# A change to a kernel

A Trainium2 kernel in Tile. Each change is traced through the code before it is run; then its result is given, and at the end why.

## The inputs

From the reference program:

~~~python
D_MODEL = 1024
BATCH = 1
SEQ = 256
DEPTH = 2
MLA_HEADS = 4
MLA_NOPE = 128
MLA_ROPE = 64
MLA_V = 128
MLA_Q_RANK = 384
MLA_KV_RANK = 256
ROPE_THETA = 10000.0
DIFF_HEADS = 4
DIFF_QK = 64
DIFF_V = 2 * DIFF_QK
MIX_WIDTH = MLA_HEADS * MLA_V + DIFF_HEADS * DIFF_V
IN_SIZES = (MLA_Q_RANK, MLA_KV_RANK, MLA_ROPE,
            DIFF_HEADS * 2 * DIFF_QK, DIFF_HEADS * 2 * DIFF_QK, DIFF_HEADS * DIFF_V)
IN_COLS = MLA_Q_RANK + MLA_KV_RANK + MLA_ROPE + 3 * DIFF_HEADS * 2 * DIFF_QK
NUM_BUCKETS = 32
MAX_DISTANCE = 128
D_FF_DENSE = 2816
N_EXPERTS = 8
TOP_K = 2
D_FF_EXPERT = 3584
N_DENSE = (DEPTH + 1) // 2
N_MOE = DEPTH // 2
DN_ALPHA = (2 * DEPTH) ** 0.25
DN_BETA = (8 * DEPTH) ** -0.25
BLOCK_Q = 128
kernel_name = "hybrid_mla_diffattn_deepnorm_moe"
_drawn_inputs = setup_inputs
def setup_inputs(seed: int = 0) -> dict:
    key = jax.random.key(seed)
    ks = jax.random.split(key, 24)
    def nrm(k, shape, scale):
        return jax.random.normal(k, shape, jnp.float32) * scale
    col_scale = jnp.concatenate([jnp.ones((IN_COLS - DIFF_HEADS * DIFF_V,), jnp.float32),
                                 jnp.full((DIFF_HEADS * DIFF_V,), DN_BETA, jnp.float32)])
    return {
        "x": nrm(ks[0], (BATCH, SEQ, D_MODEL), 1.0),
        "rel_bias": nrm(ks[1], (NUM_BUCKETS, DIFF_HEADS), 0.5),
        "w_in": nrm(ks[2], (DEPTH, D_MODEL, IN_COLS), D_MODEL ** -0.5) * col_scale,
        "mla_q_norm": 1.0 + nrm(ks[3], (DEPTH, MLA_Q_RANK), 0.02),
        "mla_kv_norm": 1.0 + nrm(ks[4], (DEPTH, MLA_KV_RANK), 0.02),
        "mla_w_uq": nrm(ks[5], (DEPTH, MLA_Q_RANK, MLA_HEADS * (MLA_NOPE + MLA_ROPE)), MLA_Q_RANK ** -0.5),
        "mla_w_uk": nrm(ks[6], (DEPTH, MLA_KV_RANK, MLA_HEADS * MLA_NOPE), MLA_KV_RANK ** -0.5),
        "mla_w_uv": nrm(ks[7], (DEPTH, MLA_KV_RANK, MLA_HEADS * MLA_V), MLA_KV_RANK ** -0.5 * DN_BETA),
        "diff_lambda": nrm(ks[8], (DEPTH, 4, DIFF_QK), 0.1),
        "diff_norm": 1.0 + nrm(ks[9], (DEPTH, DIFF_V), 0.02),
        "w_o": nrm(ks[10], (DEPTH, MIX_WIDTH, D_MODEL), MIX_WIDTH ** -0.5 * DN_BETA),
        "ln1_g": 1.0 + nrm(ks[11], (DEPTH, D_MODEL), 0.02),
        "ln1_b": nrm(ks[12], (DEPTH, D_MODEL), 0.02),
        "ln2_g": 1.0 + nrm(ks[13], (DEPTH, D_MODEL), 0.02),
        "ln2_b": nrm(ks[14], (DEPTH, D_MODEL), 0.02),
        "ffn_w_gate": nrm(ks[15], (N_DENSE, D_MODEL, D_FF_DENSE), D_MODEL ** -0.5 * DN_BETA),
        "ffn_w_up": nrm(ks[16], (N_DENSE, D_MODEL, D_FF_DENSE), D_MODEL ** -0.5 * DN_BETA),
        "ffn_w_down": nrm(ks[17], (N_DENSE, D_FF_DENSE, D_MODEL), D_FF_DENSE ** -0.5 * DN_BETA),
        "moe_router": nrm(ks[18], (N_MOE, D_MODEL, N_EXPERTS), D_MODEL ** -0.5),
        "moe_w_gate": nrm(ks[19], (N_MOE, N_EXPERTS, D_MODEL, D_FF_EXPERT), D_MODEL ** -0.5 * DN_BETA),
        "moe_w_up": nrm(ks[20], (N_MOE, N_EXPERTS, D_MODEL, D_FF_EXPERT), D_MODEL ** -0.5 * DN_BETA),
        "moe_w_down": nrm(ks[21], (N_MOE, N_EXPERTS, D_FF_EXPERT, D_MODEL), D_FF_EXPERT ** -0.5 * DN_BETA),
    }
def setup_inputs(seed=0):
    import zlib
    import numpy as np
    out = dict(_drawn_inputs(seed))
    spreads = {}
    factors = {'mla_q_norm': 8.0, 'mla_kv_norm': 8.0, 'diff_lambda': 4.604, 'diff_norm': 8.0}
    for name, (base, spread) in spreads.items():
        noise = np.random.default_rng([zlib.crc32(name.encode()), seed]).standard_normal(out[name].shape)
        drawn = base * np.exp(spread * noise) if base else spread * noise
        out[name] = __import__('jax').numpy.asarray(drawn.astype(out[name].dtype))
    for name, factor in factors.items():
        out[name] = (out[name] * factor).astype(out[name].dtype)
    return out
~~~

## The kernel

This version passes the check below. Parts that the changes do not touch are left out, as marked.

~~~python
import math
from contextlib import ExitStack, nullcontext
import numpy as np
import concourse.bass as bass
import concourse.bacc as bacc
import concourse.tile as tile
from concourse import mybir
from concourse.bass_utils import run_bass_kernel_spmd
from concourse.masks import make_identity
F32 = mybir.dt.float32
F32R = mybir.dt.float32r
BF16 = mybir.dt.bfloat16
I32 = mybir.dt.int32
# ... lines 14 to 16 left out
PSUM = bass.MemoryType.PSUM
DRAM = bass.MemoryType.DRAM
P = 128
S = 256
D = 1024
KD = D // P
DEPTH = 2
HEADS = 4
NOPE, ROPE = 128, 64
QR, KVR = 384, 256
FF = 2816
E = 8
# ... lines 29 to 34 stand in the diff
NEG = -1.0e30
C_KV, C_KR, C_DQ, C_DK, C_DV = 384, 640, 704, 1216, 1728
_INS = ['x', 'rel_bias', 'w_in', 'mla_q_norm', 'mla_kv_norm', 'mla_w_uq', 'mla_w_uk', 'mla_w_uv',
        'diff_lambda', 'diff_norm', 'w_o', 'ln1_g', 'ln1_b', 'ln2_g', 'ln2_b',
        'ffn_w_gate', 'ffn_w_up', 'ffn_w_down', 'moe_router', 'moe_w_gate', 'moe_w_up', 'moe_w_down']
def constants():
    f = np.float32
    inv = (f(1.0) / (f(10000.0) ** (np.arange(0, ROPE, 2, dtype=f) / f(ROPE)))).astype(f)
# ... lines 43 to 45 left out
    half = NBUCKET // 2
    nf = np.maximum(n, 1).astype(f)
    large = half + (np.log(nf / f(half)) / f(math.log(MAXDIST / half)) * f(NBUCKET - half)).astype(np.int32)
    bucket = np.where(n < half, n, np.minimum(large, NBUCKET - 1))
    onehot = np.zeros((NBUCKET + 1, 2 * S), f)
    for i in range(2 * S):
        if i < S:
            onehot[bucket[S - 1 - i], i] = 1.0
        else:
            onehot[NBUCKET, i] = NEG
    return {'c_rope': rope, 'c_bucket': onehot}
def bcast(ap, n=P):
    return bass.AP(tensor=ap.tensor, offset=ap.offset, ap=[[0, n]] + [list(d) for d in ap.ap])
class Route:
    def __init__(self, nc, a, pool, n_experts):
        self.nc, self.pool, self.n = nc, pool, n_experts
        gp, dve = nc.gpsimd, nc.vector
        self.rt = pool.tile([P, KD, E], F32, name="rt")
        self.rt_dram = a['moe_router'][0].rearrange("(k p) e -> p k e", p=P)
# ... lines 65 to 73 stand in the diff
        nc, gp, self.tmp = self.nc, self.nc.gpsimd, tmp
        dve, act, pe = nc.vector, nc.scalar, nc.tensor
        self.tri = tmp.tile([P, 2, P], BF16, name="tri")
        gp.memset(self.tri, 1.0)
        gp.affine_select(out=self.tri[:, 0], in_=self.tri[:, 0], compare_op=ALU.is_gt, fill=0.0, base=0,
                         pattern=[[1, P]], channel_multiplier=-1)
        self.low = tmp.tile([P, E, E], F32, name="low")
        gp.memset(self.low, 1.0)
        gp.affine_select(out=self.low, in_=self.low, compare_op=ALU.is_gt, fill=0.0, base=0,
                         pattern=[[1, E], [-1, E]], channel_multiplier=0)
        rh = tmp.tile([P, KD, E], F32R, name="rth")
        rl = tmp.tile([P, KD, E], F32R, name="rtl")
        act.activation(rh, self.rt, AF.Copy)
        dve.tensor_sub(rl, self.rt, rh.bitcast(F32))
        ps = ps_pool.tile([P, 512], F32, name="tr")
# ... lines 89 to 93 left out
        lt = tmp.tile([E, S], F32, name="lt")
        dve.tensor_copy(lt, ps[:E, :S])
        tp = ps_pool.tile([P, 512], F32, name="tr")
# ... lines 97 to 100 left out
    def choose(self):
# ... lines 102 to 105 left out
        self.maskf = pool.tile([P, 2, E], F32, name="maskf")
        self.maskb = pool.tile([P, 2, E], BF16, name="maskb")
        for t in range(2):
            lj = lg[:, t].unsqueeze(1).to_broadcast([P, E, E])
            li = lg[:, t].unsqueeze(2).to_broadcast([P, E, E])
            dve.tensor_tensor(cmp[:, t], lj, li, ALU.is_gt)
            dve.tensor_tensor(eq[:, t], lj, li, ALU.is_equal)
            dve.tensor_mul(eq[:, t], eq[:, t], self.low)
            dve.tensor_add(cmp[:, t], cmp[:, t], eq[:, t])
        dve.tensor_reduce(rank.rearrange("p t e -> p (t e)"), cmp.rearrange("p t i j -> p (t i) j"),
                          axis=AX.X, op=ALU.add)
        dve.tensor_scalar(self.maskb, rank, 1.5, None, op0=ALU.is_lt)
        dve.tensor_scalar(self.maskf, rank, 1.5, None, op0=ALU.is_lt)
    def places(self, ps_pool):
        nc, pool, tri, maskb, lg = self.nc, self.pool, self.tri, self.maskb, self.lg
        dve, act, pe = nc.vector, nc.scalar, nc.tensor
        ps = ps_pool.tile([P, 512], F32, name="tr")
        pe.matmul(ps[:, 0:E], tri[:, 0], maskb[:, 0], start=True, stop=True)
        pe.matmul(ps[:, E:2 * E], tri[:, 1], maskb[:, 0], start=True, stop=False)
        pe.matmul(ps[:, E:2 * E], tri[:, 0], maskb[:, 1], start=False, stop=True)
        pe.matmul(ps[:, 2 * E:3 * E], tri[:, 1], maskb[:, 0], start=True, stop=False)
# ... lines 127 to 134 stand in the diff
        for t in range(2):
            act.activation(gate[:, t], lg[:, t], AF.Exp, bias=nv[:, t:t + 1])
        dve.tensor_mul(gate, gate, self.maskf)
        dve.tensor_reduce(nv[:, 2:], gate, axis=AX.X, op=ALU.add)
# ... lines 139 to 151 stand in the diff
    raw = ctx.enter_context(tc.tile_pool(name="raw", bufs=RAW))
    dram = ctx.enter_context(tc.tile_pool(name="dram", bufs=1, space=DRAM))
    ident = const.tile([P, P], F32, name="ident")
    make_identity(nc, ident)
    neghalf = const.tile([P, 8], F32, name="neghalf")
    pool.memset(neghalf, -0.5)
    x_sb = const.tile([P, 2, D], F32, name="x_sb")
    def load(ap, src):
        sync.dma_start(ap, src)
        return ap
    def piece(src, parts=1):
        k, n = src.shape[1], src.shape[2]
        t = raw.tile([P, 4096], F32, name="piece")
        v = t[:, :k * n].rearrange("p (a b) -> p a b", b=n)
        for i in range(parts):
            ks = slice(i * k // parts, (i + 1) * k // parts)
            load(v[:, ks], src[:, ks])
        return v
    def rows(ap):
        return ap.rearrange("(k p) f -> p k f", p=P)
    ps_acc = ctx.enter_context(tc.tile_pool(name="ps_acc", bufs=4, space=PSUM))
    ps_mm = ctx.enter_context(tc.tile_pool(name="ps_mm", bufs=2, space=PSUM))
    ps_tr = ctx.enter_context(tc.tile_pool(name="ps_tr", bufs=2, space=PSUM))
    hd = const.tile([P, 2, 512], F32, name="hd")
    route = Route(nc, a, const, n_experts)
    attn = ExitStack()
    units = attn.enter_context(tc.tile_pool(name="units", bufs=1))
    pre = attn.enter_context(tc.tile_pool(name="pre", bufs=1))
    edge = ctx.enter_context(tc.tile_pool(name="edge", bufs=1, side="right"))
    with tc.tile_pool(name="split", bufs=4, side="right") as sp, \
            tc.tile_pool(name="work", bufs=1, side="right") as wk:
# ... lines 183 to 196 left out
        pool.affine_select(out=mask[:, P:], in_=mask[:, P:], compare_op=ALU.is_ge, fill=NEG, base=0,
                           pattern=[[-1, P]], channel_multiplier=1)
# ... lines 199 to 208 left out
            tabp = ps_tr.tile([P, 512], F32, name="tr")
# ... lines 210 to 218 left out
        def bias_flipped(shifted):
            flip = pre.tile([P, P], F32, name="do")
            pool.memset(flip, 0.0)
            pool.affine_select(out=flip, in_=flip, compare_op=ALU.not_equal, fill=1.0, base=1 - P,
                               pattern=[[1, P]], channel_multiplier=1)
            for hp in range(2):
                fl = ps_tr.tile([P, 512], F32, name="tr")
# ... lines 226 to 230 left out
            lv = lamp.rearrange("p l (c two) d -> p (l c) two d", two=2)
# ... lines 232 to 240 left out
        def split_into(h, lo, src, after=None):
            hi = act.activation(h, src, AF.Copy)
            with tc.issue_after(after.ins) if after else nullcontext():
                return hi, dve.tensor_sub(lo, src, h.bitcast(F32))
        def split(src, after=None):
            k, n = src.shape[1], src.shape[2]
            h = sp.tile([P, 1024], F32R, name="wh")
            lo = sp.tile([P, 1024], F32R, name="wl")
            hv = h[:, :k * n].rearrange("p (a b) -> p a b", b=n)
            lv = lo[:, :k * n].rearrange("p (a b) -> p a b", b=n)
            split_into(hv, lv, src, after or (norm[-1] if norm else None))
            return hv, lv
        def edge_halves():
            e = edge.tile([P, 2048], F32, name="half")
            return e[:, :D], e[:, D:]
        def early_split(src, parts):
            pair = [p_.rearrange("p (a b) -> p a b", b=src.shape[2]).bitcast(F32R) for p_ in parts]
            split_into(*pair, src)
            return pair
        UNITS = ["qT", "kT", "v", "L0", "L1a", "L1b", "cq", "rk"]
        def unit(name):
            return units.tile([P, 1024], F32, name=name)
        def split_units(srcs):
            out_ = []
            for i, src in enumerate(srcs):
                pair = [unit(UNITS[2 * i + j])[:, :].rearrange("p (a b) -> p a b", b=src.shape[2]).bitcast(F32R)
# ... lines 267 to 270 left out
        def mm3(ps, lt, rt, start, stop):
            pe.matmul(ps, lt[1], rt[0], start=start, stop=False)
            pe.matmul(ps, lt[0], rt[0], start=False, stop=False)
            pe.matmul(ps, lt[0], rt[1], start=False, stop=stop)
        def products(parts):
            for ps, lt, rt, start, stop in parts:
                pe.matmul(ps, lt[0], rt[0], start=start, stop=False)
                pe.matmul(ps, lt[0], rt[1], start=False, stop=False)
            for ps, lt, rt, start, stop in parts:
                pe.matmul(ps, lt[1], rt[0], start=False, stop=stop)
        def at(pair, *idx):
            return tuple(p[idx] for p in pair)
        ALL = slice(None)
# ... lines 284 to 307 left out
            mv = wk.tile([P, 2], F32, name="mv", bufs=2)
            rs = wk.tile([P, 1], F32, name="rs", bufs=2)
# ... lines 310 to 321 left out
                ps = ps_mm.tile([P, 512], F32, name="mm")
# ... lines 323 to 327 left out
            pss = [ps_acc.tile([P, 512], F32, name="acc") for _ in range(2)]
# ... lines 329 to 336 left out
        def bank(i):
            return ps_acc.tile([P, 512], F32, name="acc") if i // 2 % 2 else ps_mm.tile([P, 512], F32, name="mm")
# ... lines 339 to 343 left out
        def mixer(l, begin):
# ... lines 345 to 360 left out
            ps = [ps_mm.tile([P, 512], F32, name="mm") for _ in range(2)]
# ... lines 362 to 419 left out
                    tp = ps_tr.tile([P, 512], F32, name="tr")
# ... lines 421 to 429 left out
                tp = ps_tr.tile([P, 512], F32, name="tr")
# ... lines 431 to 437 left out
                    tp = ps_tr.tile([P, 512], F32, name="tr")
# ... lines 439 to 501 left out
                ps = ps_acc.tile([P, 512], F32, name="acc")
# ... lines 503 to 507 left out
                tp = ps_tr.tile([P, 512], F32, name="tr")
# ... lines 509 to 519 left out
                ps = ps_acc.tile([P, 512], F32, name="acc")
# ... lines 521 to 526 left out
                ps = ps_acc.tile([P, 512], F32, name="acc")
# ... lines 528 to 542 left out
                tp = ps_tr.tile([P, 512], F32, name="tr")
# ... lines 544 to 554 left out
                pss = [ps_mm.tile([P, 512], F32, name="mm") for _ in range(2)]
# ... lines 556 to 574 left out
            pss = [[ps_acc.tile([P, 512], F32, name="acc") for _ in range(2)] for _ in range(2)]
            def latent_values(i):
                ps = ps_mm.tile([P, 512], F32, name="mm")
                for h in range(HEADS):
                    hs = slice(h * P, (h + 1) * P)
# ... lines 580 to 594 left out
            def finish(t):
                norm.append(layer_norm(t, gb, pss[t]))
                to_xT(t)
            return finish
        def dense_ffn(l, begin):
# ... lines 600 to 604 left out
            for c0, cn in chunks:
# ... lines 606 to 608 left out
                hT = [pre.tile([P, 2, 4, P], F32, name=f"aT{j}").bitcast(F32R) for j in range(2)]
                if c0 == 0:
                    w = split_units([p_[:, k:k + 4] for p_ in pc for k in (0, 4)])
                    pst = [[p_.tile([P, 512], F32, name=n) for _ in range(2)] for p_, n in ((ps_mm, "mm"), (ps_acc, "acc"))]
# ... lines 613 to 622 left out
                        tp = ps_tr.tile([P, 512], F32, name="tr")
# ... lines 624 to 626 left out
                    pss = [[ps_acc.tile([P, 512], F32, name="acc") for _ in range(2)] for _ in range(2)]
                else:
                    for j in range(cn):
                        ps = ps_mm.tile([P, 512], F32, name="mm")
# ... lines 631 to 648 left out
            def finish(t):
                norm.append(layer_norm(t, gb, pss[t]))
                to_xT(t)
# ... lines 652 to 658 left out
        gate = ExitStack()
        units = gate.enter_context(tc.tile_pool(name="gate", bufs=1))
        tmp = gate.enter_context(tc.tile_pool(name="route", bufs=1))
# ... lines 662 to 664 left out
        w0[0] = split_units([w0[0][:, k:k + 2] for k in range(0, KD, 2)])
        begin(0)
        w0[1] = [split(w0[1][:, k:k + 2]) for k in range(0, KD, 2)]
        def first_chunk(t, m):
            products([(ps[t][m], at(xT, ALL, t, k), at(w0[m][k // 2], ALL, k % 2), k == 0, k == KD - 1)
                      for k in range(KD)])
        def first_hidden(t):
            act.activation(hd[:, t], ps[t][0], AF.Silu)
            dve.tensor_mul(hd[:, t], hd[:, t], ps[t][1])
        ps = [[p_.tile([P, 512], F32, name=n) for _ in range(2)] for p_, n in ((ps_mm, "mm"), (ps_acc, "acc"))]
        begin(1)
        for m in range(2):
            first_chunk(0, m)
        first_hidden(0)
        first_chunk(1, 0)
# ... lines 680 to 686 stand in the diff
        raw3 = ctx.enter_context(tc.tile_pool(name="raw3", bufs=2))
    moe(ctx, nc, tc, a, out, (raw, raw2, raw3, edge), x_sb, hd, route, ident, neghalf, (ps_acc, ps_mm, ps_tr), n_experts)
def moe(ctx, nc, tc, a, out, raws, x_sb, hd, route, ident, neghalf, psums, n_experts):
    sync, act, dve, pool, pe = nc.sync, nc.scalar, nc.vector, nc.gpsimd, nc.tensor
# ... lines 691 to 1003 stand in the diff
                    dve.bn_stats(st[:, hf], z[t][hf])
                dve.bn_aggr(mv, st)
                dve.tensor_scalar(mv[:, 1:2], mv[:, 1:2], 1e-5, None, op0=ALU.add)
            else:
                for hf in range(2):
                    act.activation(hd[:, hf], z[t][hf], AF.Copy, scale=-1.0 / (32 * D), accum_out=sums[:, hf:hf + 1])
                act.activation(sums[:, 2:3], sums[:, 0:1], AF.Identity, bias=sums[:, 1:2])
                act.activation(mv[:, 0:1], sums[:, 2:3], AF.Copy, scale=-32.0)
                for hf in range(2):
                    act.activation(hd[:, hf], z[t][hf], AF.Square, scale=1.0 / 32, bias=sums[:, 2:3],
                                   accum_out=sums[:, 4 + hf:5 + hf])
                pool.tensor_tensor(mv[:, 1:2], sums[:, 4:5], sums[:, 5:6], ALU.add)
                pool.tensor_scalar(mv[:, 1:2], mv[:, 1:2], 1e-5, None, op0=ALU.add)
            pool.tensor_tensor(rs, mv[:, 1:2], neghalf[:, :1], ALU.pow)
            for hf in range(2):
                v = acc[:, t, HS[hf]]
# ... lines 1020 to 1044 stand in the diff
    given = {name: np.ascontiguousarray(inputs[name]) for name in _INS}
    for name, v in {**given, **constants()}.items():
        arrays[f"in_{name}_dram"] = v
        aps[name] = nc.dram_tensor(f"in_{name}_dram", v.shape, mybir.dt.from_np(v.dtype), kind="ExternalInput").ap()
    out = nc.dram_tensor("out_0_dram", (1, S, D), F32, kind="ExternalOutput").ap()
    with tile.TileContext(nc) as tc, ExitStack() as ctx:
        body(ctx, nc, tc, aps, out)
    r = run_bass_kernel_spmd(nc, [arrays], core_ids=[0])
    return r.results[0]["out_0_dram"]
~~~

## The check

Each version is built for the chip and then run in the instruction-level simulator with its race detector on. The run must end, and the outputs must be finite and agree with the reference within bounds. A version can fail by a data race, a semaphore race, a deadlock, NaN or inf, wrong values, a read of memory that it has not written, or a refusal by the build. The simulator fills memory that was never written with NaN and refuses most reads of bytes that still belong to an earlier tile. Tile gives a tile its slot at its first write; tiles of one tag take their slots in the order in which the code first writes them, while other ready work may be reordered; a deadlock over slots is found when the kernel is built. The race detector takes semaphore waits and drains, with what follows from them, as order. Queue order serves between TensorE's matmuls and transposes, except in the row-tile case below; on another engine it does not order a compute instruction's write after an earlier compute instruction's read, whatever the distance. It also counts as data races, when nothing orders them, two engines on one PSUM bank and 32-partition quadrant, reads included; two matmuls from different row tiles of one tiling mode into one bank and quadrant; and two Pool instructions in which different Q7 cores both read or both write the same 16 partitions, the cores being counted from each operand's start partition. A wait on an engine's compute instruction covers its earlier compute instructions. Most reads of SBUF or PSUM bytes last written under another tensor's name are refused, padding included.

## Change 1, to the kernel above

~~~diff
--- before.py
+++ after.py
@@ -29,6 +29,7 @@
 FE = 3584
 RAW, RAW2 = 4, 2
 ORDER = [3, 4, 1, 0, 5, 6, 7, 2]
+BOUNDS = [32, 64, 96, 128, 160]
 NBUCKET = 32
 MAXDIST = 128
 ALPHA = (2 * DEPTH) ** 0.25
@@ -65,9 +66,6 @@
         self.iota = pool.tile([P, S], F32, name="iota")
         gp.iota(self.iota, pattern=[[1, S]], base=0, channel_multiplier=0, allow_small_or_imprecise_dtypes=True)
         self.oh = pool.tile([P, 2, P], F32, name="oh")
-        self.iota4 = pool.tile([P, 4, 32], F32, name="iota4")
-        gp.iota(self.iota4, pattern=[[0, 4], [1, 32]], base=P, channel_multiplier=0,
-                allow_small_or_imprecise_dtypes=True)
     def fetch(self):
         self.nc.gpsimd.dma_start(self.rt, self.rt_dram)
     def logits(self, ps_pool, xT, ident, tmp):
@@ -127,8 +125,13 @@
         pe.matmul(ps[:, 2 * E:3 * E], tri[:, 1], maskb[:, 1], start=False, stop=True)
         self.pos = pool.tile([P, 2, E], F32, name="pos")
         dve.tensor_copy(self.pos.rearrange("p t e -> p (t e)"), ps[:, :2 * E])
-        self.cnti = pool.tile([P, E], I32, name="cnti")
-        dve.tensor_copy(self.cnti, ps[:, 2 * E:3 * E])
+        kf = self.tmp.tile([P, E], F32, name="kf")
+        self.kind = pool.tile([P, E], I32, name="kind")
+        count = ps[:, 2 * E:3 * E]
+        dve.tensor_scalar(kf, count, BOUNDS[0] + 0.5, None, op0=ALU.is_gt)
+        for b in BOUNDS[1:]:
+            dve.scalar_tensor_tensor(kf, count, b + 0.5, kf, op0=ALU.is_gt, op1=ALU.add)
+        dve.tensor_copy(self.kind, kf)
         nv = self.tmp.tile([P, 4], F32, name="nv")
         self.gate = gate = pool.tile([P, 2, E], F32, name="gate")
         dve.tensor_reduce(nv[:, :2], lg, axis=AX.X, op=ALU.max, negate=True)
@@ -139,13 +142,8 @@
         dve.reciprocal(nv[:, 2:], nv[:, 2:])
         for t in range(2):
             dve.tensor_scalar(gate[:, t], gate[:, t], nv[:, 2 + t:3 + t], None, op0=ALU.mult)
-    def onehot(self, e, off):
-        for t in range(2):
-            self.nc.vector.tensor_scalar(self.oh[:, t], self.iota[:, off:off + P], self.pos[:, t, e:e + 1],
-                                         self.maskf[:, t, e:e + 1], op0=ALU.is_equal, op1=ALU.mult)
-        return self.oh
-    def counts(self):
-        return [self.nc.values_load(self.cnti[0:1, e:e + 1], min_val=0, max_val=S) for e in range(self.n)]
+    def kinds(self):
+        return [self.nc.values_load(self.kind[0:1, e:e + 1], min_val=0, max_val=len(BOUNDS)) for e in range(self.n)]
 def body(ctx, nc, tc, a, out, n_experts=E):
     sync, act, dve, pool, pe = nc.sync, nc.scalar, nc.vector, nc.gpsimd, nc.tensor
     const = ctx.enter_context(tc.tile_pool(name="const", bufs=1))
@@ -680,7 +678,6 @@
         route.logits(ps_tr, xT, ident, tmp)
         route.choose()
         route.places(ps_tr)
-        route.onehot(ORDER[0], 0)
         first_chunk(1, 1)
         first_hidden(1)
         gate.close()
@@ -691,313 +688,272 @@
     ps_acc, ps_mm, ps_tr = psums
     sp = ctx.enter_context(tc.tile_pool(name="msplit", bufs=3))
     mc = ctx.enter_context(tc.tile_pool(name="mconst", bufs=1))
-    wk = ctx.enter_context(tc.tile_pool(name="mwork", bufs=2))
+    wk = ctx.enter_context(tc.tile_pool(name="mwork", bufs=1))
     def split_into(h, lo, src):
         act.activation(h, src, AF.Copy)
         dve.tensor_sub(lo, src, h.bitcast(F32))
     acc = mc.tile([P, 2, D], F32, name="acc")
-    iota, iota4, pos, gate = route.iota, route.iota4, route.pos, route.gate
-    NC = FE // 512
-    def picked(src, oh, j0, n=P):
-        tp = ps_tr.tile([P, 512], F32, name="tr")
-        for j in range(4):
-            for t in range(2):
-                pe.matmul(tp[:, j * n:(j + 1) * n], src[:, t, (j0 + j) * P:(j0 + j + 1) * P], oh[:, t, :n],
-                          start=t == 0, stop=t == 1)
-        return tp
-    def slots(tp, n=P):
-        return tp[:, :4 * n].rearrange("p (k n) -> p k n", k=4)
-    def shares(e, places):
-        for t in range(2):
-            dve.tensor_scalar(route.oh[:, t], places, pos[:, t, e:e + 1], gate[:, t, e:e + 1],
-                              op0=ALU.is_equal, op1=ALU.mult)
-    def shares_turned(sc):
-        tp = ps_tr.tile([P, 512], F32, name="tr")
-        for t in range(2):
-            pe.transpose(tp[:, t * P:(t + 1) * P], route.oh[:, t], ident)
-        act.activation(sc, tp[:, :S], AF.Copy)
-    xg = [mc.tile([P, KD, P], F32R, name=n) for n in ("xgh", "xgl")]
-    xg2 = mc.tile([P, KD, P], F32, name="xg2")
-    h2 = mc.tile([P, 512], F32, name="h2")
-    hT2 = mc.tile([P, 512], F32, name="hT2")
-    def prepare(e):
-        oh = route.oh if e == ORDER[0] else route.onehot(e, 0)
-        for q in range(2):
-            ks = slice(4 * q, 4 * q + 4)
-            tp = slots(picked(x_sb, oh, 4 * q))
-            dve.tensor_copy(xg2[:, ks, :64], tp[:, :, :64])
-            split_into(xg[0][:, ks], xg[1][:, ks], tp)
+    iota, pos, gate = route.iota, route.pos, route.gate
+    HS = [slice(0, 512), slice(512, D)]
+    def bank(kind):
+        p_, n = {"mm": (ps_mm, "mm"), "acc": (ps_acc, "acc"), "tr": (ps_tr, "tr")}[kind]
+        return p_.tile([P, 512], F32, name=n)
+    def widths(i):
+        return [512, 1024, 1024, 1024] if i == 0 else [1024, 1024, 1024, 512]
+    flow = []
+    for i in range(n_experts):
+        ws = widths(i)
+        for c in range(len(ws) + 1):
+            for m in range(3):
+                cc = c if m < 2 else c - 1
+                if 0 <= cc < len(ws) and not (i == 0 and cc == 0 and m < 2):
+                    flow += [(i, cc, m, h) for h in range(ws[cc] // 256)]
+    place = {u: q for q, u in enumerate(flow)}
     raw, raw2, raw3, edge = raws
     pieces = [pool_.tile([P, 4096], F32, name="piece") for pool_ in (raw, raw, raw2, raw2, raw, raw, raw3, raw3)]
     halves = [p_[:, n * 2048:(n + 1) * 2048] for p_ in pieces for n in range(2)] + [edge.tile([P, 2048], F32, name="half")]
-    def split(src, n):
-        h = sp.tile([P, 1024], F32R, name="wh")
-        lo = sp.tile([P, 1024], F32R, name="wl")
-        hv = h.rearrange("p (a b) -> p a b", b=n)
-        lv = lo.rearrange("p (a b) -> p a b", b=n)
-        split_into(hv, lv, src)
-        return hv, lv
+    def view(u):
+        i, c, m, h = u
+        return halves[place[u] % len(halves)].rearrange("p (a b) -> p a b", b=widths(i)[c] if m < 2 else D)
+    def fetch(q):
+        if q >= len(flow):
+            return
+        i, c, m, h = u = flow[q]
+        w = a[('moe_w_gate', 'moe_w_up', 'moe_w_down')[m]][0, ORDER[i]].rearrange("(k p) n -> p k n", p=P)
+        width, off = widths(i)[c], sum(widths(i)[:c])
+        v = view(u)
+        k = v.shape[1]
+        if m < 2:
+            sync.dma_start(v, w[:, h * k:(h + 1) * k, off:off + width])
+        else:
+            k0 = off // P + h * k
+            for p in range(2 if q + 1 == len(flow) else 1):
+                n = k // 2 if q + 1 == len(flow) else k
+                sync.dma_start(v[:, p * n:(p + 1) * n], w[:, k0 + p * n:k0 + (p + 1) * n])
+    def done(u):
+        fetch(place[u] + len(halves))
+    def picked(src, oh, j0):
+        tp = bank("tr")
+        for j in range(4):
+            for t in range(2):
+                pe.matmul(tp[:, j * P:(j + 1) * P], src[:, t, (j0 + j) * P:(j0 + j + 1) * P], oh[:, t],
+                          start=t == 0, stop=t == 1)
+        return tp
+    def four(tp):
+        return tp.rearrange("p (k n) -> p k n", k=4)
+    def onehot(dst, e, off, weight):
+        for t in range(2):
+            dve.tensor_scalar(dst[:, t], iota[:, off:off + P], pos[:, t, e:e + 1], weight[:, t, e:e + 1],
+                              op0=ALU.is_equal, op1=ALU.mult)
+    def shares(sc, e, off):
+        onehot(oh, e, off, gate)
+        tp = bank("tr")
+        for t in range(2):
+            pe.transpose(tp[:, t * P:(t + 1) * P], oh[:, t], ident)
+        act.activation(sc, tp[:, :S], AF.Copy)
+    h_all = hd.rearrange("p a b -> p (a b)")
+    def whole(tag, n=1024, pool_=wk):
+        return pool_.tile([P, n], F32, name=tag)
+    def part(tag, pool_=wk):
+        return pool_.tile([P, 1024], F32R, name=tag)
+    oh = route.oh
+    backs = [mc.tile([P, S], F32, name=f"sc{n}") for n in range(2)]
+    sc2 = mc.tile([P, S], F32, name="sc2")
+    def scatter(sc, n, total=None, last=False):
+        for t in range(2):
+            for hf in range(2):
+                ps = total[t][hf] if total else bank("tr")
+                pe.matmul(ps, sc[:n, t * P:(t + 1) * P], hd[:n, hf], start=not total, stop=last or not total)
+                if not total:
+                    o = acc[:, t, HS[hf]]
+                    dve.tensor_add(o, o, ps)
+    def split(src):
+        h, lo = part("wh", sp), part("wl", sp)
+        n = src.shape[-1]
+        split_into(h[:, :n], lo[:, :n], src)
+        return h, lo
     def mm3(ps, lt, rt, start, stop):
         pe.matmul(ps, lt[1], rt[0], start=start, stop=False)
         pe.matmul(ps, lt[0], rt[0], start=False, stop=False)
-        return pe.matmul(ps, lt[0], rt[1], start=False, stop=stop)
-    HS = [slice(0, 512), slice(512, D)]
-    class Many:
-        spare, late = (ps_acc, "acc"), False
-        def __init__(self, e, first):
-            self.y = [ps_acc.tile([P, 512], F32, name="acc") for m in range(2)]
-        def given(self, oh):
-            self.hT = self.parts(picked(hd, oh, 0))
-        def parts(self, tp):
-            hT = [wk.tile([P, 512], F32R, name=n, bufs=1) for n in ("hTh", "hTl")]
-            split_into(hT[0], hT[1], tp)
-            return hT
-        def up(self, c, w, between, free):
-            ps = [ps_mm.tile([P, 512], F32, name="mm") for m in range(2)]
+        pe.matmul(ps, lt[0], rt[1], start=False, stop=stop)
+    class Part:
+        def __init__(self, x, hT0, n, off, parts, kinds):
+            self.n, self.off, self.parts, self.kinds = n, off, parts, kinds
+            self.g = P // n
+            self.y = [bank("acc") for _ in range(2 if n == P else 1)]
+            self.blocks, self.hT0 = 0, hT0
+            if parts:
+                self.x = [part("xgh"), part("xgl")]
+                for k in range(0, 1024, 256):
+                    split_into(*[t[:, k:k + 256] for t in self.x], x[:, k:k + 256])
+                self.h, self.hT = h_all, [part("hT"), part("xg")]
+                if hT0 is not None:
+                    split_into(*[t[:, :512] for t in self.hT], hT0)
+            elif not off:
+                self.x, self.h, self.hT = x, h_all, [whole("hT")]
+            elif off < P:
+                self.x, self.h, self.hT = x, whole("h2", 256), [whole("hT2", 256)]
+            else:
+                if n == P:
+                    self.x, self.h, self.hT = whole("wh", pool_=sp), whole("wl", pool_=sp), [whole("wh", pool_=sp)]
+                else:
+                    self.x, self.h, self.hT = whole("x2", 256), whole("h2", 256), [whole("hT2", 256)]
+        def tokens(self, k):
+            if self.parts:
+                return [t[:, k * P:(k + 1) * P] for t in self.x]
+            if self.off == P:
+                return self.x[:, k * self.n:(k + 1) * self.n]
+            return self.x[:, k * P + self.off:k * P + self.off + self.n]
+        def products(self, m, v, k0):
+            w = v.shape[2] // self.g
+            if k0 == 0:
+                self.ps = [bank(self.kinds[m]) for _ in range(-(-w // 512))]
+            b = min(w, 512)
+            for k in range(k0, k0 + v.shape[1]):
+                at = dict(start=k == 0, stop=k == KD - 1)
+                if self.parts:
+                    s = split(v[:, k - k0])
+                    for j, ps in enumerate(self.ps):
+                        mm3(ps, self.tokens(k), [x[:, j * 512:(j + 1) * 512] for x in s], **at)
+                    continue
+                for j, ps in enumerate(self.ps):
+                    for g in range(self.g):
+                        pe.matmul(ps[g * self.n:(g + 1) * self.n, :b], self.tokens(k),
+                                  v[:, k - k0, g * w + j * b:g * w + (j + 1) * b], **at)
+        def active(self, m, width):
+            w = width // self.g
+            for j, ps in enumerate(self.ps):
+                b = min(w, 512)
+                h = self.h[:, j * 512:j * 512 + b]
+                if m == 0:
+                    act.activation(h, ps[:, :b], AF.Silu)
+                else:
+                    dve.tensor_mul(h, h, ps[:, :b])
+        def into_hT(self, j0, tp):
+            n = tp.shape[-1]
+            if self.parts:
+                split_into(*[x[:, j0:j0 + n] for x in self.hT], tp)
+            else:
+                act.activation(self.hT[0][:, j0:j0 + n], tp, AF.Copy)
+        def turned(self, width):
+            self.blocks = width // self.g // P
+            for j0 in range(0, self.blocks, 4):
+                tp, nb = bank("tr"), min(4, self.blocks - j0)
+                for j in range(nb):
+                    pe.transpose(tp[:, j * P:(j + 1) * P], self.h[:, (j0 + j) * P:(j0 + j + 1) * P], ident)
+                self.into_hT(j0 * P, tp[:, :nb * P])
+        def hidden(self, j):
+            if self.blocks:
+                c0 = j % self.blocks * P + j // self.blocks * self.n
+            elif self.off == P:
+                c0 = j * self.n
+            elif not self.parts:
+                return self.hT0[:, j * P + self.off:j * P + self.off + self.n]
+            else:
+                c0 = j * P
+            x = [t[:, c0:c0 + self.n] for t in self.hT]
+            return x if self.parts else x[0]
+        def down(self, v, j0, first, last):
+            w = min(D // self.g, 512)
+            for j in range(2):
+                at = dict(start=first and j0 + j == 0, stop=last and j == 1)
+                if self.parts:
+                    s = split(v[:, j])
+                    for hf in range(2):
+                        mm3(self.y[hf], self.hidden(j0 + j), [x[:, HS[hf]] for x in s], **at)
+                    continue
+                for hf, y in enumerate(self.y):
+                    for g in range(self.g):
+                        pe.matmul(y[g * self.n:(g + 1) * self.n, :w], self.hidden(j0 + j),
+                                  v[:, j, hf * 512 + g * w:hf * 512 + (g + 1) * w], **at)
+        def end(self):
+            rows = slice(self.off % P, self.off % P + self.n)
+            to = hd.rearrange("p a b -> p (a b)")
+            w = min(D // self.g, 512)
+            for i in range(D // w):
+                g, hf = i % self.g, i // self.g
+                copy = act.copy if i % 2 else dve.tensor_copy
+                copy(to[rows, i * w:(i + 1) * w], self.y[hf][g * self.n:(g + 1) * self.n, :w])
+    A, ACC, TR = "mm", "acc", "tr"
+    CLASSES = [[(32, 0, False, (A, A))],
+               [(64, 0, False, (A, A))],
+               [(64, 0, False, (A, A)), (32, 64, False, (ACC, ACC))],
+               [(P, 0, True, (A, ACC))],
+               [(P, 0, True, (A, A)), (32, P, False, (ACC, ACC))],
+               [(P, 0, True, (A, A)), (P, P, False, (TR, TR))]]
+    def expert(i, cls, x, hT0, mine):
+        e, ws = ORDER[i], widths(i)
+        final = i + 1 == n_experts
+        parts = [Part(x, hT0, *p_) for p_ in CLASSES[cls]]
+        beyond = [p_ for p_ in parts if p_.off == P]
+        for p_ in beyond:
+            onehot(oh, e, P, route.maskf)
+            w = 4 * p_.n
+            for src, j0, to in ((x_sb, 0, p_.x[:, :w]), (x_sb, 4, p_.x[:, w:2 * w]), (hd, 0, p_.hT[0][:, :w])):
+                if src is x_sb or i == 0:
+                    act.activation(four(to), four(picked(src, oh, j0))[:, :, :p_.n], AF.Copy)
+        at_once = cls == 5
+        def down(c):
+            for h in range(ws[c] // 256):
+                u = (i, c, 2, h)
+                for p_ in reversed(parts):
+                    p_.down(view(u), 2 * h, c == 0, c + 1 == len(ws) and h + 1 == ws[c] // 256)
+                done(u)
+        for c, width in enumerate(ws):
+            if i == 0 and c == 0:
+                continue
             for m in range(2):
-                for k0 in range(0, KD, 2):
-                    s = split(w[m][k0 // 4][:, k0 % 4:k0 % 4 + 2], 512)
-                    for k in range(k0, k0 + 2):
-                        self.last = mm3(ps[m], [x[:, k] for x in xg], [x[:, k - k0] for x in s], k == 0, k == KD - 1)
-                    if k0 % 4 == 2:
-                        self.more(c, m, w[m][k0 // 4], k0 - 2)
-                        free(m, k0 // 4)
-                if m == 0:
-                    between()
-                    self.h = wk.tile([P, 512], F32, name="h", bufs=1)
-                    act.activation(self.h, ps[0], AF.Silu)
-            dve.tensor_mul(self.h, self.h, ps[1])
-        def more(self, c, m, w, k0):
-            pass
-        def last2(self):
-            pass
-        def turned(self):
-            tp = ps_tr.tile([P, 512], F32, name="tr")
-            for j in range(4):
-                pe.transpose(tp[:, j * P:(j + 1) * P], self.h[:, j * P:(j + 1) * P], ident)
-            self.hT = self.parts(tp)
-        def finish(self, w, free, total):
-            self.down(NC - 1, w, free)
-        def down(self, c, w, free, between=None):
-            for j in range(4):
-                s = split(w[j // 2][:, j % 2:j % 2 + 1], D)
-                for hf in range(2):
-                    mm3(self.y[hf], [x[:, j * P:(j + 1) * P] for x in self.hT], [x[:, 0, HS[hf]] for x in s],
-                        c == 0 and j == 0, c == NC - 1 and j == 3)
-                if j % 2:
-                    free(j // 2)
-                if j == 1 and between:
-                    between()
-        def end(self):
-            act.activation(hd[:, 0], self.y[0], AF.Copy)
-            dve.tensor_copy(hd[:, 1], self.y[1])
-    class Few:
-        spare, late = (ps_acc, "acc"), False
-        def __init__(self, e, first):
-            self.xg = xg2[:, :, :64]
-            self.y = [ps_acc.tile([P, 512], F32, name="acc") for m in range(2)]
-            self.hT = slots(hT2)[:, :, :64]
-        def given(self, oh):
-            act.activation(self.hT, slots(picked(hd, oh, 0, 64), 64), AF.Copy)
-        def pair(self, ps, lt, rts, start, stop):
-            for g in range(2):
-                self.last = pe.matmul(ps[g][64 * g:64 * g + 64], lt, rts[g], start=start, stop=stop)
-        def up(self, c, w, between, free):
-            ps = ps_mm.tile([P, 512], F32, name="mm")
-            for k in range(KD):
-                self.pair([ps, ps], self.xg[:, k], [w[m][k // 4][:, k % 4] for m in range(2)], k == 0, k == KD - 1)
-                if k == 3:
-                    between()
-                if k == 3:
-                    free(0, 0)
-            for u in ((0, 1), (1, 0), (1, 1)):
-                free(*u)
-            self.h = wk.tile([P, 512], F32, name="h", bufs=1)
-            act.activation(self.h[:64], ps[:64], AF.Silu)
-            dve.tensor_mul(self.h[:64], self.h[:64], ps[64:])
-        def last2(self):
-            pass
-        def turned(self):
-            tp = ps_tr.tile([P, 512], F32, name="tr")
-            for j in range(4):
-                pe.transpose(tp[:, j * 64:(j + 1) * 64], self.h[:64, j * P:(j + 1) * P], ident[:64, :64])
-            act.activation(self.hT, slots(tp, 64), AF.Copy)
-        def finish(self, w, free, total):
-            self.down(NC - 1, w, free)
-        def down(self, c, w, free):
-            with tc.issue_after(self.last.ins):
-                for j in range(4):
-                    self.pair(self.y, self.hT[:, j], [w[j // 2][:, j % 2, hs] for hs in HS],
-                              c == 0 and j == 0, c == NC - 1 and j == 3)
-                    if j % 2:
-                        free(j // 2)
-        def end(self):
-            pool.memset(hd[64:], 0.0)
-            act.activation(hd[:64, 0], self.y[0][:64], AF.Copy)
-            dve.tensor_copy(hd[:64, 1], self.y[1][64:])
-    class More(Many):
-        n = P
-        spare, late = (ps_tr, "tr"), True
-        def __init__(self, e, first):
-            Many.__init__(self, e, first)
-            self.e, self.first = e, first
-            self.y2 = [ps_acc.tile([P, 512], F32, name="acc") for m in range(2)]
-            self.todo = True
-        def pick2(self):
-            self.todo = False
-            oh = route.onehot(self.e, P)
-            if self.first:
-                act.activation(hT2[:, :4 * self.n], picked(hd, oh, 0, self.n)[:, :4 * self.n], AF.Copy)
-            for q in range(2):
-                act.activation(xg2[:, 4 * q:4 * q + 4, :self.n], slots(picked(x_sb, oh, 4 * q, self.n), self.n),
-                               AF.Copy)
-        def products2(self, w, k0):
-            for k in range(k0, k0 + 4):
-                pe.matmul(self.ps, xg2[:, k], w[:, k - k0], start=k == 0, stop=k == KD - 1)
-        def act2(self, m):
-            if m == 0:
-                act.activation(h2, self.ps, AF.Silu)
-            else:
-                dve.tensor_mul(h2, h2, self.ps)
-        def more(self, c, m, w, k0):
-            if k0 == 0:
-                if self.todo:
-                    with tc.issue_after(self.last.ins):
-                        self.pick2()
-                elif m == 0:
-                    self.turned2()
-                self.ps = ps_tr.tile([P, 512], F32, name="tr")
-            self.products2(w, k0)
-            if k0 + 4 == KD:
-                self.act2(m)
-        def turned2(self):
-            tp = ps_tr.tile([P, 512], F32, name="tr")
-            for j in range(4):
-                pe.transpose(tp[:, j * P:(j + 1) * P], h2[:, j * P:(j + 1) * P], ident)
-            act.activation(hT2, tp, AF.Copy)
-        def last2(self):
-            self.turned2()
-            self.sc2 = h2[:, :S]
-            shares(self.e, self.places)
-            shares_turned(self.sc2)
-        def down2(self, c, w):
-            for hf in range(2):
-                for j in range(4):
-                    pe.matmul(self.y2[hf], hT2[:, j * P:(j + 1) * P], w[j // 2][:, j % 2, HS[hf]],
-                              start=c == 0 and j == 0, stop=c == NC - 1 and j == 3)
-        places = iota[:, P:]
-        def down(self, c, w, free, between=None):
-            self.down2(c, w)
-            Many.down(self, c, w, free, between)
-        def finish(self, w, free, total):
-            def add():
-                act.activation(hd[:, 0], self.y2[0], AF.Copy)
-                dve.tensor_copy(hd[:, 1], self.y2[1])
-                scatter(self.sc2, total)
-            self.down(NC - 1, w, free, add)
-    class Some(More):
-        n = 32
-        places = iota4.rearrange("p a b -> p (a b)")
-        def products2(self, w, k0):
-            for k in range(k0, k0 + 4, 2):
-                for g in range(4):
-                    pe.matmul(self.ps[32 * g:32 * g + 32, :256], xg2[:, k + g // 2, :32],
-                              w[:, k - k0 + g // 2, g % 2 * 256:g % 2 * 256 + 256], start=k == 0, stop=k == KD - 2)
-        def act2(self, m):
-            a, b = h2[:64, :256], h2[:64, 256:]
-            act.activation(b, self.ps[64:, :256], AF.Copy)
-            dve.tensor_add(b, b, self.ps[:64, :256])
-            if m == 0:
-                act.activation(a, b, AF.Silu)
-            else:
-                dve.tensor_mul(a, a, b)
-        def turned2(self):
-            tp = ps_tr.tile([P, 512], F32, name="tr")
-            for b in range(2):
-                pe.transpose(tp[:, b * 64:(b + 1) * 64], h2[:64, b * P:(b + 1) * P], ident[:64, :64])
-            act.activation(hT2[:, :P].rearrange("p (a b n) -> p a b n", a=2, b=2),
-                           tp[:, :P].rearrange("p (b a n) -> p a b n", a=2, b=2), AF.Copy)
-        def down2(self, c, w):
-            for hf in range(2):
-                for j in range(4):
-                    pe.matmul(self.y2[hf][32 * j:32 * j + 32], hT2[:, 32 * j:32 * j + 32], w[j // 2][:, j % 2, HS[hf]],
-                              start=c == 0, stop=c == NC - 1)
-    def scatter(sc, total=None, last=False):
-        for t in range(2):
-            for hf in range(2):
-                ps = total[t][hf] if total else ps_tr.tile([P, 512], F32, name="tr")
-                pe.matmul(ps, sc[:, t * P:(t + 1) * P], hd[:, hf], start=not total, stop=last or not total)
-                if not total:
-                    o = acc[:, t, HS[hf]]
-                    dve.tensor_add(o, o, ps)
-    flow = [(i, c, m) for i in range(n_experts) for c in range(0 if i else 1, NC + 1) for m in range(3)
-            if (m < 2 and c < NC) or (m == 2 and c)]
-    place = {u: g for g, u in enumerate(flow)}
-    def fetch(q):
-        g, half = q // 2, q % 2
-        if g >= len(flow):
-            return
-        i, c, m = flow[g]
-        w = a[('moe_w_gate', 'moe_w_up', 'moe_w_down')[m]][0, ORDER[i]].rearrange("(k p) n -> p k n", p=P)
-        src = w[:, :, c * 512:(c + 1) * 512] if m < 2 else w[:, 4 * c - 4:4 * c]
-        k, parts = src.shape[1] // 2, 2 if g + 1 == len(flow) else 1
-        v = view(g)[half]
-        for p in range(parts):
-            ks = slice(p * k // parts, (p + 1) * k // parts)
-            sync.dma_start(v[:, ks], src[:, half * k + ks.start:half * k + ks.stop])
-    def view(g):
-        return [halves[q % len(halves)].rearrange("p (a b) -> p a b", b=512 if flow[g][2] < 2 else D)
-                for q in (2 * g, 2 * g + 1)]
-    def expert(i, way, before, after, mine):
-        c0 = 0 if i else 1
-        wy = way(ORDER[i], i == 0)
-        def done(u, half):
-            fetch(2 * place[u] + half + len(halves))
-        for c in range(c0, NC):
-            us = [(i, c, 0), (i, c, 1)]
-            def between():
-                if c > c0:
-                    wy.turned()
-                if c == c0 and not i:
-                    wy.given(route.onehot(ORDER[0], 0))
-                    for t in range(2):
-                        act.activation(acc[:, t], x_sb[:, t], AF.Copy, scale=ALPHA)
-                if c == c0 + 1:
-                    shares(ORDER[i], iota[:, :P])
-                    if i:
-                        scatter(before)
-                if c == c0 + 2:
-                    shares_turned(mine)
-            wy.up(c, [view(place[u]) for u in us], between, lambda m, half: done(us[m], half))
+                for h in range(width // 256):
+                    u = (i, c, m, h)
+                    for p_ in parts:
+                        p_.products(m, view(u), h * (KD * 256 // width))
+                    done(u)
+                if m == 0 and c > (i == 0) and not at_once:
+                    for p_ in parts:
+                        p_.turned(ws[c - 1])
+                for p_ in parts:
+                    p_.active(m, width)
             if c:
-                wy.down(c - 1, view(place[i, c, 2]), lambda half: done((i, c, 2), half))
-        if after is not None and not wy.late:
-            prepare(ORDER[i + 1])
-        wy.turned()
-        wy.last2()
-        if after is not None and wy.late:
-            prepare(ORDER[i + 1])
+                down(c - 1)
+            if at_once and c + 1 < len(ws):
+                for p_ in parts:
+                    p_.turned(width)
+        for p_ in parts:
+            p_.turned(ws[-1])
+        if beyond:
+            shares(sc2, e, P)
+        if not final:
+            onehot(oh, ORDER[i + 1], 0, route.maskf)
         total = None
-        if after is None:
-            total = [[p_.tile([P, 512], F32, name=n) for hf in range(2)] for p_, n in ((ps_mm, "mm"), wy.spare)]
+        if final:
+            total = [[bank(k) for hf in range(2)] for k in ("mm", "tr" if beyond else "acc")]
             for t in range(2):
                 for hf in range(2):
                     pe.matmul(total[t][hf], ident, acc[:, t, HS[hf]], start=True, stop=False)
-            free = halves[2 * place[i, NC - 1, 0] % len(halves)]
+            free = halves[place[i, 2, 2, 0] % len(halves)]
             gb = [free[:, m * D:(m + 1) * D] for m in range(2)]
             for v, n in zip(gb, ('ln2_g', 'ln2_b')):
                 sync.dma_start(v, bcast(a[n][1]))
-        wy.finish(view(place[i, NC, 2]), lambda half: done((i, NC, 2), half), total)
-        wy.end()
-        if after is None:
-            scatter(mine, total, True)
+        down(len(ws) - 1)
+        for p_ in beyond:
+            p_.end()
+            scatter(sc2, p_.n, total)
+        used = sum(p_.n for p_ in parts if p_.off < P)
+        for r0, r1 in ((32, 64), (64, P), (96, P)):
+            if r0 >= used and not (r0 == 96 and used <= 64):
+                pool.memset(hd[r0:r1], 0.0)
+        for p_ in parts:
+            if p_.off < P:
+                p_.end()
+        if final:
+            scatter(mine, P, total, True)
             last_norm(total, gb)
     def last_norm(z, gb):
         o = out.rearrange("o (t p) d -> p (o t) d", p=P)
-        sums = wk.tile([P, 8], F32, name="sums", bufs=1)
+        sums = wk.tile([P, 8], F32, name="sums")
         for t in range(2):
-            mv = wk.tile([P, 2], F32, name="mv")
-            rs = wk.tile([P, 1], F32, name="rs")
+            mv = wk.tile([P, 2], F32, name=f"mv{t}")
+            rs = wk.tile([P, 1], F32, name=f"rs{t}")
             if t == 0:
                 st = wk.tile([P, 2, 6], F32, name="st")
                 for hf in range(2):
@@ -1020,25 +976,27 @@
                 dve.scalar_tensor_tensor(v, z[t][hf], mv[:, 0:1], gb[0][:, HS[hf]], op0=ALU.subtract, op1=ALU.mult)
                 dve.scalar_tensor_tensor(v, v, rs, gb[1][:, HS[hf]], op0=ALU.mult, op1=ALU.add)
                 sync.dma_start(o[:, t, HS[hf]], v)
-    backs = [mc.tile([P, S], F32, name=f"sc{n}") for n in range(2)]
-    mine, before = backs[0], None
     for q in range(len(halves)):
         fetch(q)
-    cnt = route.counts()
-    prepare(ORDER[0])
+    kinds = route.kinds()
+    engines = [e_.engine for e_ in (pe, act, dve, sync, pool)]
     for i, e in enumerate(ORDER):
-        after = backs[(i + 1) % 2] if i + 1 < n_experts else None
-        with tc.If(cnt[e] > 64) as c64:
-            with tc.If(cnt[e] > P) as c128:
-                with tc.If(cnt[e] > P + 32) as c160:
-                    expert(i, More, before, after, mine)
-                with c160.Else():
-                    expert(i, Some, before, after, mine)
-            with c128.Else():
-                expert(i, Many, before, after, mine)
-        with c64.Else():
-            expert(i, Few, before, after, mine)
-        before, mine = mine, after
+        tc.switch_hint({en: kinds[e] for en in engines}, len(CLASSES), f"expert{i}")
+        if i == 0:
+            onehot(oh, e, 0, route.maskf)
+        xg, hT0 = whole("xg"), None
+        for q in range(2):
+            (act.copy if q else dve.tensor_copy)(xg[:, q * 512:(q + 1) * 512], picked(x_sb, oh, 4 * q))
+        if i == 0:
+            hT0 = mc.tile([P, 512], F32, name="hT0")
+            act.activation(hT0, picked(hd, oh, 0), AF.Copy)
+            for t in range(2):
+                act.activation(acc[:, t], x_sb[:, t], AF.Copy, scale=ALPHA)
+        else:
+            scatter(backs[(i - 1) % 2], P)
+        shares(backs[i % 2], e, 0)
+        for cls in tc.Switch(kinds[e], len(CLASSES), f"expert{i}"):
+            expert(i, cls, xg, hT0, backs[i % 2])
 def kernel(**inputs):
     nc = bacc.Bacc("TRN2", target_bir_lowering=False, num_devices=1)
     arrays, aps = {}, {}
~~~

### Trace

1. The hunks, in order.
- `BOUNDS = [32, 64, 96, 128, 160]` is added.
- `iota4` (512 B) goes.
- `places`: `cnti` becomes `kind` (I32), built through `kf` from PSUM `ps[:, 2E:3E]`.
- `onehot` leaves `Route`; `counts` becomes `kinds` (0..5).
- The early `route.onehot(ORDER[0], 0)` goes.
- `moe`: `mwork` drops to `bufs=1`; weights flow in 2048-column units through `halves`; `Part` and six `CLASSES` replace four classes. `wk` tags: `xg`, `xgh`, `xgl`, `hT`, `h2`, `hT2`, `x2`. `sp` tags: `wh`, `wl` (3 slots each). PSUM tags: `mm` (2), `acc` (4), `tr` (2).
- `last_norm`: tags `mv0`, `mv1`, `rs0`, `rs1`.
- Main loop: `xg`, `hT0`, `scatter` and `shares` move outside the branch; `tc.Switch` replaces the nested `If`.

2. `kind`. `scalar_tensor_tensor(kf, count, b + 0.5, kf, ...)` has one PSUM tensor input and one SBUF input. The Trainium skill, "PSUM — Partial Sum Buffer", allows VectorE at most one tensor input from PSUM, so this is legal. A count of 32 gives 0, 33 gives 1, 128 gives 3, 161 gives 5. Class capacities are 32, 64, 96, 128, 160, 256, which match.

3. Weight flow. `halves` has 8·2 + 1 = 17 entries. Width 1024: view `[P, 2, 1024]`, h = 0..3, `k0 = 2h`, covering k 0..7. Width 512: view `[P, 4, 512]`, h = 0..1, `k0 = 4h`. Both width lists sum to 3584 = `FE`. Down unit for i>0, c=3: off 3072, `k0 = 24 + 2h`, ending at row block 27 of 28. Is the order of use that of `flow`? Both run gate c, up c, down c−1. `done(u)` refills the half just read, 17 places on, after the reads in code order. Can `gb` be overwritten? After `place[7, 2, 2, 0]` only 5 units remain, so `fetch` returns early for that half, and `down(2)` has read it before the `ln2` DMA is written in the code.

4. Indices of a small part, n=32, g=4, width 1024: w=256, one bank, group g writes partitions 32g..32g+31, columns 0..255. Each group owns its quadrant, so each `start` clears only its own bits. All 128 partitions are written before `act.activation(h, ps[:, :b], AF.Silu)`. `turned` gives `blocks = 2`; hidden block j lies in group j//2, sub-block j%2, and `c0 = j % blocks * P + j // blocks * n` picks that. At width 512, blocks = 1 and `c0 = 32j`. For i=0, `c > (i == 0)` is false at c=1, so `down(0)` runs with `blocks == 0` and reads `hT0`. At c=2 `turned(ws[1])` precedes `active`, so `h` is transposed before Silu overwrites it. The values line up.

5. `hd` rows before `scatter(..., P)`. used=32: memsets 32:64 and 64:128. used=64: 64:128. used=96: 96:128. used=128: none. The two Pool memsets of class 0 write disjoint partitions. A `beyond` part writes rows 0..n−1 and `scatter(sc2, p_.n, total)` reads only `hd[:n]`, before the main `end()` rewrites them. `oh`: `shares` leaves gates in it; `onehot(oh, ORDER[i + 1], 0, route.maskf)` restores the mask after `shares(sc2, ...)`, and i=0 has its own call. No unwritten byte is read here.

6. PSUM slots. Class 2: `acc` holds 1+1 `y` plus 1 product, or 2 `total` at the end: 4. Class 3: 2 `y` plus 2 up banks: 4; at the end 2 `y` plus 2 `total`. Class 4: 3 `y` plus 1; `mm` is shared by gate and up, and Silu frees it without needing the up product. Class 5: 4 `y`; `tr` holds 2 products, and `at_once` moves `turned` behind `active(1)`, which frees them. In the final expert with `beyond`, `shares(sc2, ...)` uses `tr` before `total` takes both banks, and `scatter` with `total` asks for none. No cycle forms in PSUM. `end()` alternates ScalarE and VectorE on one `y` tile; Tile serializes two engines on one bank of a tile.

7. `sp` in class 5. `wh` holds `x` and `hT[0]`, leaving one slot; `wl` holds `h`, leaving two. Each `split` is consumed by `mm3` instructions that need only `x`, `hT` and held banks, so one slot turns over. Slower, but it closes.

8. SBUF per partition. Before: `xgh`, `xgl`, `xg2` 12288; `h2`, `hT2` 4096; `hTh`, `hTl`, `h` 6144; `acc` 8192; `backs` 2048: 32768 B. After: `xg`, `xgh`, `xgl`, `hT` 16384; `h2`, `hT2`, `x2` 3072; `acc` 8192; `backs` 2048; `sc2` 1024; `hT0` 2048: 32768 B. `iota4` frees 512 B. There is no growth, and this holds only because `hT[1]` shares tag `xg`.

9. Tag `xg`, one slot. Outside the branch: `xg, hT0 = whole("xg"), None`, written by two copies of `picked(x_sb, ...)`. Inside classes 3 to 5: `self.h, self.hT = h_all, [part("hT"), part("xg")]`, a second tile of the same tag in the same `bufs=1` pool. Its first write is `split_into(*[t[:, :512] for t in self.hT], hT0)` for i=0, and `into_hT` for later experts. It needs the slot that the outer `xg` holds. When does that slot come free? A tile's release depends on all of its accessors. Within class 3 the last read is `split_into(..., x[:, 768:1024])`, which precedes the write. But the same outer tile is also read in the arms of classes 0 to 2, by `self.x[:, k * P + self.off:...]` in every `products` up to the last chunk. A conditional block is scheduled as one unit, with nothing from outside interleaved. The release of the outer `xg` therefore follows the whole `Switch`, while the arm of class 3 cannot end without the `dve.tensor_sub` into `hT[1]`, which waits for that release. Arm waits on slot, slot waits on the end of the block. All six arms are built whatever the counts are, so the cycle does not depend on the data, and it arises at i=0. No printed line frees the outer tile inside an arm. The removed code kept every tile that crossed an `If` in `mc` under a name never allocated again. How `tc.Switch` places releases per arm, the Trainium skill does not say.

10. Remaining places. `mv{t}` and `rs{t}` get one tag each, which makes up for `bufs=1`. `hT0` is allocated once. `kinds` loads `kind[0:1, e]` after the VectorE copy writes it. `tc.switch_hint` is a new call whose checks are not printed.

11. Weighing. Indices, PSUM slots, first writes and space all close. The one open fault is step 9: a one-slot tag held from outside the branch and requested again inside it. It is met at build time, before any run-time fault, on every input. The version would pass only if the slot were released arm by arm. The forecast is a deadlock over the `xg` slot, found when the kernel is built.

Verdict before the run: it deadlocks (chance of passing: 30 in 100).

### Result

The version deadlocked.

~~~text
DeadlockException: Deadlock detected!
Tile xg_5959 (needed by I-5961, InstTensorTensor from kernel.py::694) is waiting for a slot of tag 'xg' (without tag= or offset=, a tile's tag is its name) of pool 'mwork' (bufs=1); all of that tag's slots are held by xg_4740.
Tile wh_6169 (needed by I-6171, InstActivation from kernel.py::693) is waiting for a slot of tag 'wh' (without tag= or offset=, a tile's tag is its name) of pool 'msplit' (bufs=3); all of that tag's slots are held by wh_6138, wh_6148, wh_6159.
If the tiles on a line above must be live at the same time, raise bufs= for their tag or give some of them another tag.
  line 1008, in kernel: with tile.TileContext(nc) as tc, ExitStack() as ctx:
~~~

## Trying a fix

Step 9 found this: xg_5959, whose DVE write I-5961 waits, is likely the `part("xg")` in `self.hT`, and xg_4740 the outer `whole("xg")`. The wh_6169 wait follows. The repair reuses `x`, already split into `xgh` and `xgl`, without another slot.

~~~diff
--- before.py
+++ after.py
@@ -787,5 +787,5 @@
                 for k in range(0, 1024, 256):
                     split_into(*[t[:, k:k + 256] for t in self.x], x[:, k:k + 256])
-                self.h, self.hT = h_all, [part("hT"), part("xg")]
+                self.h, self.hT = h_all, [part("hT"), x.bitcast(F32R)]
                 if hT0 is not None:
                     split_into(*[t[:, :512] for t in self.hT], hT0)
~~~

The arm no longer asks for an `xg` slot; its low half overwrites `x` after all four splits have read it, ordered by tile accesses. Space is unchanged and each class has at most one part with `parts` true. The risks are dependences between arms, which now write the outer tile as they already write `hd`, and a further build fault or race that the deadlock hid. Success is likelier than not. Chance of passing: 70 in 100.

The patched version was refused by the build.

~~~text
DOES NOT COMPILE: [INTERNAL_ERROR] [NCC_INLA001] Unhandled exception with message: === BIR verification failed ===
Reason: Instruction output is consumed by FP32r matmult I-6141 but is not rounded to FP32r
Instruction: I-4750
Opcode: TensorCopy
Instruction Source: (TensorCopy: I-4750)Source Kernel "kernel:"File "kernel.py",line 989
Output index: 0
Argument AP:
Access Pattern: [[1024,128],[1,512]]
Offset: 0
Memory Location: {xg_4740}@SB<0,200864>(128x4096)#Internal DebugInfo: <xg_4740||[128, 1024]>
[cut]
~~~

### A second try, on top of the first

The first cause held: the build got past the slots. Its patch fell short. Matmult I-6141, an `mm3` product, reads tile xg_4740 as FP32r, while I-4750, the outer copy of columns 0 to 511 at line 989, writes it as plain fp32; the patch's `x.bitcast(F32R)` made both uses one tile. The message is cut. `hT[1]` therefore needs a tile with rounded writes only, and, if that tile takes tag `xg`, `x` must not hold that slot across the `Switch`. Outside, the two picks can be split straight into `xgh` and `xgl`. Classes 3 to 5 use that pair as it is; classes 0 to 2 add it into an `xg` tile of their own arm. The slot is then requested only inside arms, without the 4096 B per partition of another tile and without repeated picks.

~~~diff
--- before.py
+++ after.py
@@ -784,8 +784,5 @@
             self.blocks, self.hT0 = 0, hT0
             if parts:
-                self.x = [part("xgh"), part("xgl")]
-                for k in range(0, 1024, 256):
-                    split_into(*[t[:, k:k + 256] for t in self.x], x[:, k:k + 256])
-                self.h, self.hT = h_all, [part("hT"), x.bitcast(F32R)]
+                self.x, self.h, self.hT = x, h_all, [part("hT"), part("xg")]
                 if hT0 is not None:
                     split_into(*[t[:, :512] for t in self.hT], hT0)
@@ -885,4 +882,8 @@
         e, ws = ORDER[i], widths(i)
         final = i + 1 == n_experts
+        if not CLASSES[cls][0][2]:
+            joined = whole("xg")
+            dve.tensor_add(joined, x[0].bitcast(F32), x[1].bitcast(F32))
+            x = joined
         parts = [Part(x, hT0, *p_) for p_ in CLASSES[cls]]
         beyond = [p_ for p_ in parts if p_.off == P]
@@ -985,7 +986,7 @@
         if i == 0:
             onehot(oh, e, 0, route.maskf)
-        xg, hT0 = whole("xg"), None
+        xg, hT0 = [part("xgh"), part("xgl")], None
         for q in range(2):
-            (act.copy if q else dve.tensor_copy)(xg[:, q * 512:(q + 1) * 512], picked(x_sb, oh, 4 * q))
+            split_into(*[t[:, q * 512:(q + 1) * 512] for t in xg], picked(x_sb, oh, 4 * q))
         if i == 0:
             hT0 = mc.tile([P, 512], F32, name="hT0")
~~~

Every printed write to the operands of `mm3` is now made through F32R, and no arm requests a tag held outside it: `xgh` and `xgl` cross the branch, `xg` lives only in arms. The four 4096 B slots stay. Classes 0 to 2 take the rounded low half back, a small loss that the other classes already accept. A later race or refusal, hidden so far, is the main risk. Chance of passing: 72 in 100.

The patched version passed the check.

The run confirms that the patched version builds and passes, though the patch was not run on a chip. It cures the fault: `xg` is now requested inside arms only, and each tile that `mm3` reads has rounded writes. It gives up the plain fp32 copy of the picks: classes 0 to 2 now split too and add the halves back. That the rounded low half costs little was not measured separately.

## Why change 1 failed

The deciding rule is the message's own: without `tag=` or `offset=`, a tile's tag is its name, and with `bufs=1` a second tile of that tag waits until the first gives up its slot. The deadlock shows that an outer tile was not released inside the arm, although its last read there comes earlier in the code. Before the change, `hTl` had its own tag, so no tile held from outside stood in its way.

The first repair met a second rule, which the build's verifier states: an output consumed by an FP32r matmul must be rounded to FP32r. A bitcast changes how the reader takes the bytes, not how an earlier instruction wrote them. Columns written through the F32R view later did not excuse the plain fp32 copy into the same tile.

On a chip. The build stops while the instructions are being ordered, so no program exists and nothing reaches a chip.

The trace in hindsight. Step 9 decided the first fault: it named the tag, the holder and the waiting `dve.tensor_sub`. One sentence there is false: "kept every tile that crossed an `If` in `mc`". `route.oh`, `pos`, `gate` and `hd` live in `const`, and `halves` come from `raw`, `raw2`, `raw3` and `edge`.

Step 9 rested on release placement in `tc.Switch`, and step 10 on the checks of `tc.switch_hint`; neither is printed. The deadlock does not show that the reads in classes 0 to 2 are the reason the slot stays held. The patched version keeps the lines of steps 6 and 7, so their slot counts build. The refusal after the first try came from that patch's bitcast, so the trace had no second fault to find.

To carry over. When a change reuses a tag to save SBUF, check whether tiles of that tag written before a conditional block still hold slots that an arm needs when it allocates the same tag; with `bufs=1` one such tile is enough. When a repair reuses the tile itself through an F32R view that an FP32r matmul reads, check that the earlier writes to the bytes it reads are rounded too, even where a later rounded write covers them.
